# A change to a kernel

A Trainium2 kernel in raw Bass. Each change is traced through the code before it is run; then its result is given, and at the end why.

## The inputs

From the reference program:

~~~python
D_MODEL = 1024
BATCH = 1
SEQ = 256
DEPTH = 1
CHUNK = 64
HEAD_DIM = 64
N_RWKV_HEADS = 8
N_FOX_HEADS = 8
D_RWKV = N_RWKV_HEADS * HEAD_DIM
D_FOX = N_FOX_HEADS * HEAD_DIM
D_MIX = D_RWKV + D_FOX
DECAY_LORA = 64
AAA_LORA = 64
GATE_LORA = 128
R_OFF = 0
K_OFF = D_RWKV
V_OFF = 2 * D_RWKV
WD_OFF = 3 * D_RWKV
AD_OFF = WD_OFF + DECAY_LORA
GD_OFF = AD_OFF + AAA_LORA
RWKV_COLS = GD_OFF + GATE_LORA
FOX_COLS = 4 * D_FOX + N_FOX_HEADS
D_IN = RWKV_COLS + FOX_COLS
Q_BLOCK = 128
N_EXPERTS = 32
TOP_K = 4
D_EXPERT = D_MODEL
SWIGLU_ALPHA = 1.702
SWIGLU_LIMIT = 7.0
EXPERT_BLOCK = 256
NORM_EPS = 1e-6
GN_EPS = 64e-5
N_MOD = 6
kernel_name = 'hybrid_rwkv7_fox_moe_adaln_block'
_drawn_inputs = setup_inputs
def setup_inputs(seed: int = 0):
    key = jax.random.key(seed)
    ks = jax.random.split(key, 32)
    f32 = jnp.float32
    L = DEPTH
    nrm = lambda k, shape, s: jax.random.normal(k, shape, f32) * s
    gain = lambda k, shape: 1.0 + 0.05 * jax.random.normal(k, shape, f32)
    return {
        'x': nrm(ks[0], (BATCH, SEQ, D_MODEL), 1.0),
        'c': nrm(ks[1], (BATCH, D_MODEL), 1.0),
        'w_ada': nrm(ks[2], (L, D_MODEL, N_MOD * D_MODEL), D_MODEL ** -0.5),
        'b_ada': nrm(ks[3], (L, N_MOD * D_MODEL), 0.02),
        'norm1_g': gain(ks[4], (L, D_MODEL)),
        'w_in': nrm(ks[5], (L, D_MODEL, D_IN), D_MODEL ** -0.5),
        'mu_shift': jax.random.uniform(ks[6], (L, RWKV_COLS), f32),
        'w0': jax.random.uniform(ks[7], (L, D_RWKV), f32, -6.0, -1.0),
        'w2': nrm(ks[8], (L, DECAY_LORA, D_RWKV), 0.5 * DECAY_LORA ** -0.5),
        'a0': nrm(ks[9], (L, D_RWKV), 0.5),
        'a2': nrm(ks[10], (L, AAA_LORA, D_RWKV), AAA_LORA ** -0.5),
        'g2': nrm(ks[11], (L, GATE_LORA, D_RWKV), GATE_LORA ** -0.5),
        'k_k': 0.85 + nrm(ks[12], (L, D_RWKV), 0.05),
        'k_a': gain(ks[13], (L, D_RWKV)),
        'r_k': nrm(ks[14], (L, N_RWKV_HEADS, HEAD_DIM), 0.1),
        'gn_w': gain(ks[15], (L, D_RWKV)),
        'gn_b': nrm(ks[16], (L, D_RWKV), 0.02),
        'b_f': jax.random.uniform(ks[17], (L, N_FOX_HEADS), f32, 1.0, 5.0),
        'q_norm_g': gain(ks[18], (L, HEAD_DIM)),
        'k_norm_g': gain(ks[19], (L, HEAD_DIM)),
        'o_norm_g': gain(ks[20], (L, HEAD_DIM)),
        'w_out': nrm(ks[21], (L, D_MIX, D_MODEL), D_MIX ** -0.5),
        'norm2_g': gain(ks[22], (L, D_MODEL)),
        'w_router': nrm(ks[23], (L, D_MODEL, N_EXPERTS), D_MODEL ** -0.5),
        'b_router': nrm(ks[24], (L, N_EXPERTS), 0.01),
        'w_gate_up': nrm(ks[25], (L, N_EXPERTS, D_MODEL, 2 * D_EXPERT), D_MODEL ** -0.5),
        'b_gate_up': nrm(ks[26], (L, N_EXPERTS, 2 * D_EXPERT), 0.02),
        'w_down': nrm(ks[27], (L, N_EXPERTS, D_EXPERT, D_MODEL), D_EXPERT ** -0.5),
        'b_down': nrm(ks[28], (L, N_EXPERTS, D_MODEL), 0.02),
        'final_g': gain(ks[29], (D_MODEL,)),
    }
def setup_inputs(seed=0):
    import zlib
    import numpy as np
    out = dict(_drawn_inputs(seed))
    spreads = {}
    factors = {'gn_w': 2.972,
     'gn_b': 4.077,
     'q_norm_g': 4.365,
     'k_norm_g': 4.3,
     'b_router': 3.106,
     'b_gate_up': 6.822,
     'b_down': 8.0}
    for name, (base, spread) in spreads.items():
        noise = np.random.default_rng([zlib.crc32(name.encode()), seed]).standard_normal(out[name].shape)
        drawn = base * np.exp(spread * noise) if base else spread * noise
        out[name] = jnp.asarray(drawn.astype(out[name].dtype))
    for name, factor in factors.items():
        out[name] = (out[name] * factor).astype(out[name].dtype)
    return out
~~~

## The kernel

This version passes the check below. Parts that the changes do not touch are left out, as marked.

~~~python
import concourse.bass as bass
from concourse import mybir
from contextlib import ExitStack
F32 = mybir.dt.float32
F32R = mybir.dt.float32r
I32 = mybir.dt.int32
I8 = mybir.dt.int8
U32 = mybir.dt.uint32
ALU = mybir.AluOpType
ACT = mybir.ActivationFunctionType
AX = mybir.AxisListType
P = 128
D = 1024
KT = D // P
T = 256
TT = T // P
# ... lines 17 to 23 left out
NE = 32
TOPK = 4
CT = 4
CAP = P // CT
NQ = D // CT
# ... lines 29 to 48 left out
ALPHA = 1.702
# ... lines 50 to 57 left out
def build(nc, x, c, w_ada, b_ada, norm1_g, w_in, mu_shift, w0, w2, a0, a2, g2, k_k, k_a, r_k, gn_w,
# ... lines 59 to 61 left out
    with ctx:
        sems = {}
        def S(name):
            if name not in sems:
                sems[name] = ctx.enter_context(nc.semaphore(name))
            return sems[name]
# ... lines 68 to 79 left out
        both = Region((nc.sbuf_base + 63) // 64 * 64)
        raw = both("raw", [P, RING, KT, NC])
        ident = both("ident", [P, P])
        items = both("items", [1, NI + 3], I32)
        n_items = both("n_items", [1, 2], I32)
        last_item = both("last_item", [1, NE], I32)
        first_item = both("first_item", [1, NE + 1], I32)
# ... lines 87 to 92 stand in the diff
        xT = moe("xT", [P, 2, CT, CAP])
        aT = moe("aT", [P, 4, 2, CAP])
        xg = moe("xg", [P, NQ])
        evy = moe("evy", [P, NQ])
        gatehot = moe("gatehot", [P, TT, CT, CAP])
        gated = moe("gated", [P, 4, 2, CAP])
        sig = gated
        gate2q = moe("gate2q", [P, NQ])
        ups = moe("ups", [P, 4, 2, CAP])
# ... lines 102 to 104 left out
        scat = moe("scat", [P, T])
        onehot = moe("onehot", [P, TT, CAP])
        bias_i = moe("bias_i", [P, 4, 4])
        spare = moe("spare", [P, 1])
        dn2 = [place(f"dn2_{u}", [P, 2 * D], F32, base + n * SLOT)[0] for u, n in enumerate((19, 21, 25))]
        def at_slot(n, name, shape, dt=F32, off=0):
            return place(name, shape, dt, base + n * SLOT + off)[0]
# ... lines 112 to 115 left out
        x_sb = at_slot(4, "x_sb", [P, TT, D])
# ... lines 117 to 164 left out
        yinv = at_slot(11, "yinv", [P, T], off=3072)
# ... lines 166 to 172 left out
        ones = tail("ones", [P, P])
# ... lines 174 to 178 left out
        hsum = tail("hsum", [P, CAP])
# ... lines 180 to 185 left out
        csw = tail("csw", [P, KT, CAP + NROWS - 1])
        sumsel = tail("sumsel", [P, NROWS])
        rowv = at_slot(16, "rowv", [NROW, P])
        xsq = at_slot(8, "xsq", [P, TT, D])
        csil = tail("csil", [P, KT])
# ... lines 191 to 203 left out
        ysq = at_slot(22, "ysq", [P, NF, T])
        mix_r = at_slot(23, "mix_r", [P, NF, T])
# ... lines 206 to 212 stand in the diff
        h2T = at_slot(12, "h2T", [P, KT, T])
        bgu = at_slot(14, "bgu", [NE, 2 * D])
        wr = at_slot(0, "wr", [P, KT, NE])
        bdn = at_slot(1, "bdn", [P, D])
        rt = Region(base + 2 * SLOT)
        brt = rt("brt", [P, NE])
# ... lines 219 to 240 left out
        ss2 = rt("ss2", [P, 3])
        shcol = rt("shcol", [P, KT])
        shprod = rt("shprod", [P, KT, NE])
        shw = rt("shw", [P, NE])
        rs2 = rt("rs2", [P, 2])
        assert rt.at <= base + 4 * SLOT
        x1q = at_slot(16, "x1q", [P, D])
        gate2 = at_slot(8, "gate2", [P, D])
# ... lines 249 to 252 left out
        mod_d = nc.dram_tensor("mod_rows", [4 * D], F32, kind="Internal").ap()
        cum_d = nc.dram_tensor("cum_rows", [NH * T], F32, kind="Internal").ap()
        bank = [ctx.enter_context(nc.psum_tensor(f"bank{i}", [P, NC], F32)) for i in range(8)]
# ... lines 256 to 300 left out
        def pairs(b, at=0):
            first = at + b // 2 * 2 * P + b % 2
            return slice(first, first + 2 * P - 1, 2)
        def halves(half):
            return slice(half * HD, half * HD + HD), slice((1 - half) * HD, (1 - half) * HD + HD)
        def tile_of(h):
            return h // 2, slice(HD * (h % 2), HD * (h % 2) + HD)
# ... lines 308 to 311 left out
        def _(sp):
            sp.dma_start(x_sb[:, :, :], x[0].rearrange("(t p) n -> p t n", p=P)).then_inc(S("x_in"), 16)
            for n, (kind, j) in enumerate(stream):
# ... lines 315 to 323 left out
            for cc in range(KT):
# ... lines 325 to 329 left out
            for n, u in enumerate((0, 2)):
                sp.wait_ge(S("half_used"), n + 1)
                load_dn(sp, 0, u, 0)
# ... lines 333 to 339 stand in the diff
                load_gu(sp, 1, u, 1)
            load_dn(sp, 1, 2, 1)
            def next_gu(e, before, p):
                for u in range(KT):
# ... lines 344 to 366 left out
            for n in range(2 * TT):
                t, cols = n // 2, slice(n % 2 * NC, (n % 2 + 1) * NC)
# ... lines 369 to 372 left out
        def _(pool):
            made = [0]
            def step(ins):
                made[0] += 1
                ins.then_inc(S("pool_step"), 1)
                pool.wait_ge(S("pool_step"), made[0])
# ... lines 379 to 385 left out
            g.memset(ones[:, :], 1.0).then_inc(S("consts"), 1)
# ... lines 387 to 400 left out
            g.tensor_tensor(center[:, :], center[:, :], ident[:, :], ALU.add).then_inc(S("consts"), 1)
# ... lines 402 to 410 left out
            for half in range(2):
                rows = slice(half * HD, half * HD + HD)
                step(g.tensor_copy(levd[rows, :, :], lev[rows, 0:len(LEVELS) - 1, rows]))
                step(g.tensor_copy(levdT[rows, :, :], levT[rows, 0:len(LEVELS) - 1, rows]))
            g.iota(slots[:, :], pattern=[[1, CAP]], base=1, channel_multiplier=0,
                   allow_small_or_imprecise_dtypes=True).then_inc(S("consts"), 1)
            g.memset(LR[:, :, :, :], 0.0).then_inc(S("LR_zero"), 1)
            for t in (Td, TdT):
                g.tensor_copy(t[:, :, :], identd[:, :].unsqueeze(1).to_broadcast([P, NU, BLK])).then_inc(S("T_ident"), 1)
# ... lines 420 to 424 left out
            for part in range(4):
                hs = slice(2 * part, 2 * part + 2)
                mask = causal[:, :].unsqueeze(1).to_broadcast([P, 2, P])
                step(g.tensor_tensor(cumm[:, hs, :], cumb[:, hs, 0:P], mask, ALU.add))
                g.tensor_tensor(cumb[:, hs, P:T], cumb[:, hs, P:T], mask, ALU.add).then_inc(S("tiles_ready"), 1)
                pool.wait_ge(S("tiles_ready"), part + 1)
            pool.wait_ge(S("p_mm"), INT)
            g.memset(TF[HD:P, :, 0:HD], 0.0).then_inc(S("tiles_ready"), 1)
            pool.wait_ge(S("tiles_ready"), 5)
            pool.wait_ge(S("y_mm"), 3)
            pool.dma_start(x1[:, :, :], x[0].rearrange("(t p) n -> p t n", p=P)).then_inc(S("late_in"), 16)
            pool.wait_ge(S("s_ev"), NH)
# ... lines 437 to 449 stand in the diff
            pool.dma_start(gate2[:, :], mod_d[3 * D:4 * D].partition_broadcast(P)).then_inc(S("late2_in"), 16)
            pool.dma_start(bgu[:, :], b_gate_up[0]).then_inc(S("late2_in"), 16)
# ... lines 452 to 455 left out
            step(g.iota(least[:, :], pattern=[[CAP, MAXB]], base=0, channel_multiplier=0,
                        allow_small_or_imprecise_dtypes=True))
# ... lines 458 to 474 stand in the diff
                if not isinstance(i, int):
                    pool.wait_ge(S("st_mm"), i)
                for t in range(TT):
                    ins = g.tensor_tensor(gatehot[:, t, :, :], onehot[:, t, :].unsqueeze(1).to_broadcast([P, CT, CAP]),
                                          gates[:, t, bass.ds(e_i, 1)].unsqueeze(2).to_broadcast([P, CT, CAP]),
                                          ALU.mult)
                ins.then_inc(S("gatehot_ready"), 1)
# ... lines 482 to 488 left out
        def _(act_e):
            a = nc.scalar
            nrows = 0
            for name, src in (('c', c[0]), ('norm1_g', norm1_g[0]), ('mu_shift', mu_shift[0]), ('w0', w0[0]),
                              ('a0', a0[0]), ('k_k', k_k[0]), ('k_a', k_a[0]), ('gn_w', gn_w[0]),
                              ('gn_b', gn_b[0]), ('b_ada', b_ada[0, 0:2 * D])):
# ... lines 495 to 515 left out
            act_e.wait_ge(S("ms_ready"), 1)
            a.activation(rs[:, :], ss[:, :], ACT.Sqrt).then_inc(S("rms_ready"), 1)
# ... lines 518 to 520 left out
            a.activation(first4[:, :], bank[4][:, :], ACT.Copy).then_inc(S("quarters_ready"), 1)
            act_e.wait_ge(S("modc_ready"), 1)
            for k in range(4):
                act_e.wait_ge(S("xnT"), k // 2 + 1)
                a.activation(hT[:, k, :], bank[k // 2][:, (k % 2) * T:(k % 2) * T + T], ACT.Identity,
                             bias=modc[:, k:k + 1], scale=modc[:, 8 + k:9 + k]).then_inc(S("hT_ready"), 1)
# ... lines 527 to 549 left out
            def root(t, cols, k):
                act_e.wait_ge(S("hms"), k)
                a.activation(t[:, 0:cols], t[:, 0:cols], ACT.Sqrt).then_inc(S("hrms"), 1)
# ... lines 553 to 566 left out
            a.activation(e_b[:, :, :], dtmp[:, :, :], ACT.Exp, scale=-1.0).then_inc(S("exps"), 1)
# ... lines 568 to 573 left out
            a.activation(logd[:, :, P:T], dtmp[:, :, P:T], ACT.Exp, scale=-1.0).then_inc(S("exps"), 1)
# ... lines 575 to 580 left out
            a.activation(mid4[:, :], bank[4][:, :], ACT.Copy).then_inc(S("quarters_ready"), 1)
            act_e.wait_ge(S("tm_src"), 3)
            act_e.dma_start(brows[:, :], b_ada[0, 2 * D:].rearrange("(r n) -> r n", n=NC)).then_inc(S("brows_in"), 16)
            def take_tm(n):
# ... lines 585 to 588 left out
                a.activation(dst, src, ACT.Copy).then_inc(S("tm_ev"), 1)
# ... lines 590 to 598 left out
            for cc in range(TT):
                act_e.wait_ge(S("mv_mm"), cc + 1)
                dst = MVA[:, :, 0, :] if cc else MV0[:, :].rearrange("p (h v) -> p h v", h=NH)
                a.activation(dst, bank[2 + cc][:, :].rearrange("p (h v) -> p h v", h=NH), ACT.Copy).then_inc(S("mv_ev"), 1)
            take_tile(23)
            root(qkinv, 2 * T, 2)
            def take_x(s):
# ... lines 606 to 609 left out
                a.activation(XT_[rows, s % 2, :], bank[4][rows, :], ACT.Copy).then_inc(S("x_ev"), 1)
# ... lines 611 to 629 left out
            def take_prT(h):
# ... lines 631 to 633 left out
                a.activation(prT[:, h % 2, :], bank[5][:, 0:3 * P], ACT.Copy).then_inc(S("prT_ready"), 1)
# ... lines 635 to 641 left out
            a.activation(last8[:, :], bank[3][:, :], ACT.Copy).then_inc(S("quarters_ready"), 1)
            take_prT(3)
            for n, (dst, b) in enumerate(((TMV0[:, :], 4), (TMA[:, 0:4, :, :].rearrange("p h a v -> p (h a v)"), 6),
                                          (TMA[:, 4:8, :, :].rearrange("p h a v -> p (h a v)"), 7))):
                act_e.wait_ge(S("tx_mm"), n + 1)
                a.activation(dst, bank[b][:, :], ACT.Copy).then_inc(S("tx_ev"), 1)
# ... lines 648 to 650 left out
            a.activation(Z1[:, :, :], bank[4][:, 0:T].rearrange("p (m v) -> p m v", m=NF), ACT.Copy)\
             .then_inc(S("z_ev"), 1)
            for t in range(2):
                act_e.wait_ge(S("y_mm"), 2 + t)
                a.activation(yT[:, 2 * t:2 * t + 2, :], bank[(7, 4)[t]][:, :].rearrange("p (m t) -> p m t", m=2),
                             ACT.Copy).then_inc(S("yT_ready"), 1)
            take_prT(5)
            soften(6)
            for t in range(2):
# ... lines 660 to 670 stand in the diff
            act_e.wait_ge(S("o_mm"), NH)
            for t in range(2):
                a.activation(osq[:, 2 * t:2 * t + 2, :], bank[2 + t][:, :].rearrange("p (m t) -> p m t", m=2),
                             ACT.Square).then_inc(S("osq"), 1)
            root(oinv, T, 4)
# ... lines 676 to 682 stand in the diff
                a.activation(rs2[:, t:t + 1], ss2[:, t:t + 1], ACT.Sqrt).then_inc(S("rms_ready"), 1)
            act_e.wait_ge(S("x1_ready"), 2)
            a.activation(x1q[:, :], x1[:, 0, :], ACT.Square, accum_out=ss2[:, 0:1]).then_inc(S("ss_ready"), 1)
            root2(0)
# ... lines 687 to 705 stand in the diff
                act_e.wait_ge(S("gu_mm"), 8 * i + 8)
                act_e.wait_ge(S("turned"), i + 1)
                a.activation(evg[:, :], bank[0][:, :], ACT.Copy).then_inc(S("gu_ev"), 1)
# ... lines 709 to 720 stand in the diff
                act_e.wait_ge(S("gate_ready"), i + 1)
                a.activation(sig[:, :, :, :], gated[:, :, :, :], ACT.Silu, scale=ALPHA).then_inc(S("sig_ready"), 1)
            def item(i):
# ... lines 724 to 737 stand in the diff
            with act_e.Fori(0, NE // 2 - 1) as q:
                after = act_e.value_load(first_item[0:1, bass.ds(2 * q, 1)], min_val=0, max_val=NI)
# ... lines 740 to 753 left out
            a.activation(spare[:, :], ident[:, 0:1], ACT.Sqrt)
            act_e.wait_ge(S("scattered"), after + 1)
            def square(n):
                t, cols = n // 2, slice(n % 2 * NC, (n % 2 + 1) * NC)
                a.activation(yq[:, cols], bank[4 + n][:, :], ACT.Square, accum_out=ss3[:, n:n + 1]).then_inc(S("ss_ready"), 1)
            def root3(t):
                act_e.wait_ge(S("ms_ready"), 4 + t)
                a.activation(rs3[:, t:t + 1], ss3[:, 2 * t:2 * t + 1], ACT.Sqrt).then_inc(S("rms_ready"), 1)
# ... lines 762 to 769 left out
        def _(dve):
            v = nc.vector
            made = [0]
            def step(ins):
                made[0] += 1
                ins.then_inc(S("dve_step"), 1)
                dve.wait_ge(S("dve_step"), made[0])
# ... lines 777 to 779 left out
            def stt(out_, in0, s, in1, op0, op1):
                return v.scalar_tensor_tensor(out=out_, in0=in0, scalar=s, in1=in1, op0=op0, op1=op1)
# ... lines 782 to 788 left out
            ts(ss[:, :], ss[:, :], 1.0 / D, NORM_EPS, ALU.mult, ALU.add).then_inc(S("ms_ready"), 1)
            dve.wait_ge(S("rms_ready"), 1)
# ... lines 791 to 799 left out
            v.tensor_copy(hback[:, :].rearrange("p (h c) -> p h c", h=2),
                          sumsel[:, 0:2].unsqueeze(2).to_broadcast([P, 2, HD])).then_inc(S("hback_ready"), 1)
# ... lines 802 to 891 left out
            def take_lr(us):
                for u in us:
                    dve.wait_ge(S("lr_mm"), u + 1)
                    b = bank[4 + u % 4][:, :].rearrange("p (a b t) -> p a (b t)", a=2, b=2)
                    v.copy_predicated(LR[:, u, :, :].rearrange("p (a b) t -> p a (b t)", a=2),
                                      lrmask[:, :, :].rearrange("p b t -> p (b t)").unsqueeze(1)
                                      .to_broadcast([P, 2, 2 * P]), b).then_inc(S("lr_ev"), 1)
# ... lines 899 to 956 left out
            def weigh(h):
# ... lines 958 to 962 left out
                dve.wait_ge(S("tiles_ready"), h // 2 + 1)
# ... lines 964 to 1007 left out
            ts(yinv[:, :], bank[6][:, 0:T], 1.0 / HD, GN_EPS, ALU.mult, ALU.add).then_inc(S("hms"), 1)
# ... lines 1009 to 1029 left out
            dve.wait_ge(S("late_in"), 16 * 7)
            step(stt(scale2[:, :], scale2[:, :], 1.0, n2g[:, :], ALU.add, ALU.mult))
            for t in range(TT):
                tt(h2[:, t, :], x1[:, t, :], scale2[:, :], ALU.mult)
            step(tt(n2g[:, :], gate1[:, :], scale2[:, :], ALU.mult))
            step(tt(shprod[:, :, :], shprod[:, :, :], shcol[:, :].unsqueeze(2).to_broadcast([P, KT, NE]), ALU.mult))
            v.tensor_reduce(shw[:, :], shprod[:, :, :].rearrange("p k e -> p e k"), AX.X, ALU.add).then_inc(S("shw_ready"), 1)
            def add_router_rows(n):
                t, j = n // 2, n % 2
                cols = slice(j * NC, (j + 1) * NC)
                dve.wait_ge(S("wo_mm"), n + 1)
                step(tt(xtmp[:, 0, :], bank[WO_BANK[n]][:, :], n2g[:, cols], ALU.mult))
                tt(h2[:, t, cols], h2[:, t, cols], xtmp[:, 0, :], ALU.add).then_inc(S("h2p_ready"), 1)
                dve.wait_ge(S("h2p_ready"), n + 1)
            def add_mix(n):
                t, j = n // 2, n % 2
# ... lines 1046 to 1056 stand in the diff
            add_router_rows(2)
            dve.wait_ge(S("ss_ready"), TT + 1)
# ... lines 1059 to 1079 stand in the diff
            step(i)
            for t in range(TT):
# ... lines 1082 to 1087 left out
            tt(texp[:, :, :], top8[:, :, 0:TOPK], top8[:, :, 0:1].to_broadcast([P, TT, TOPK]), ALU.subtract)\
                .then_inc(S("tdiff"), 1)
            for t in range(TT):
                i = tt(gk[:, t, :, :], iota_e[:, :].unsqueeze(1).to_broadcast([P, TOPK, NE]),
                       idxf[:, t, 0:TOPK].unsqueeze(2).to_broadcast([P, TOPK, NE]), ALU.is_equal)
# ... lines 1093 to 1097 left out
            step(v.reciprocal(tsum[:, :], tsum[:, :]))
            step(tt(texp[:, :, :], texp[:, :, :], tsum[:, :].unsqueeze(2).to_broadcast([P, TT, TOPK]), ALU.mult))
            for t in range(TT):
                i = tt(gk[:, t, :, :], gk[:, t, :, :],
                       texp[:, t, :].unsqueeze(2).to_broadcast([P, TOPK, NE]), ALU.mult)
# ... lines 1103 to 1107 left out
            step(tt(ge[:, :, :], bank[2][:, 2 * NE:3 * NE].unsqueeze(1).to_broadcast([P, MAXB, NE]),
                    least[:, :].unsqueeze(2).to_broadcast([P, MAXB, NE]), ALU.is_gt))
            step(v.tensor_reduce(nblk[:, :], ge[:, :, :].rearrange("p j e -> p e j"), AX.X, ALU.add))
            step(v.tensor_tensor_scan(binc[:, :], ones[:, 0:NE], nblk[:, :], 0.0, ALU.mult, ALU.add))
            step(tt(bexc[:, :], binc[:, :], nblk[:, :], ALU.subtract))
            step(stt(pos[:, :, :], bexc[:, :].unsqueeze(1).to_broadcast([P, TT, NE]), float(CAP),
                     bank[2][:, 0:TT * NE].rearrange("p (t e) -> p t e", t=TT), ALU.mult, ALU.add))
            step(stt(pos[:, :, :], pos[:, :, :], 1.0, sel[:, :, :], ALU.add, ALU.mult))
# ... lines 1116 to 1123 stand in the diff
            ts(last_item[:, :], binc[0:1, :], -1.0, None, ALU.add).then_inc(S("items_ready"), 1)
            ts(n_items[:, :], binc[0:1, NE - 1:NE].to_broadcast([1, 2]), float(-NE), None, ALU.add).then_inc(S("items_ready"), 1)
            v.memset(first_item[:, 0:1], 0).then_inc(S("items_ready"), 1)
            v.tensor_copy(first_item[:, 1:NE + 1], binc[0:1, :]).then_inc(S("items_ready"), 1)
            dve.wait_ge(S("bias_T"), 1)
            bT = bank[1][:, :].rearrange("p (s e) -> p s e", e=NE)
            for j in range(4):
# ... lines 1131 to 1141 stand in the diff
                    self.i, self.at = i, {}
                def step(self, name, ins):
                    self.at[name] = len(self.at) + 1
                    ins.then_inc(S("item_step"), 1)
                def wait(self, name):
                    dve.wait_ge(S("item_step"), self.i * K + self.at[name])
            def select(i):
                e_i = dve.value_load(items[0:1, bass.ds(i + 1, 1)], min_val=0, max_val=NE - 1)
                for t in range(TT):
                    ins = ts(onehot[:, t, :], slots[:, :], pos[:, t, bass.ds(e_i, 1)], None, ALU.is_equal)
                ins.then_inc(S("onehot_ready"), 1)
            def pick_tokens(i, body):
                body.step("slots", ts(slots[:, :], slots[:, :], float(CAP), None, ALU.add))
# ... lines 1155 to 1162 left out
            turned = bank[2][:, :].rearrange("p (b j c) -> p b j c", b=4, j=4)
            def join(i, body):
                dve.wait_ge(S("turned"), i + 2)
                body.wait("bias")
                body.step("gate", tt(gated[:, :, :, :], turned[:, :, 0:2, :],
                                     bias_i[:, :, 0:2].unsqueeze(3).to_broadcast([P, 4, 2, CAP]), ALU.add))
                body.wait("gate")
                ts(gated[:, :, :, :], gated[:, :, :, :], LIMIT, None, ALU.min).then_inc(S("gate_ready"), 1)
                tt(ups[:, :, :, :], turned[:, :, 2:4, :],
                   bias_i[:, :, 2:4].unsqueeze(3).to_broadcast([P, 4, 2, CAP]), ALU.add).then_inc(S("tr_ev"), 1)
# ... lines 1173 to 1180 left out
            def take_y(i):
                dve.wait_ge(S("dn_mm"), 4 * i + 4)
                dve.wait_ge(S("scattered"), i + 1)
                tt(evy[:, :], bank[1][:, 0:NQ], gate2q[:, :], ALU.mult).then_inc(S("y_ev"), 1)
            def item(i):
                body = Body(i)
                pick_tokens(i, body)
                pick_bias(i, body)
                if not isinstance(i, int):
# ... lines 1190 to 1195 stand in the diff
            with dve.Fori(1, n_it) as i:
                item(i)
# ... lines 1198 to 1200 left out
            def mean(t):
                dve.wait_ge(S("ss_ready"), 2 * TT + 1 + 2 * t + 2)
                step(ts(ss3[:, 2 * t:2 * t + 1], ss3[:, 2 * t:2 * t + 1], 1.0 / D, NORM_EPS, ALU.mult, ALU.add))
# ... lines 1204 to 1210 stand in the diff
                dve.wait_ge(S("ss_ready"), 2 * TT + 2 + n)
                stt(yo[:, t, cols], bank[4 + n][:, :], rs3[:, t:t + 1], fg[:, cols], ALU.mult, ALU.mult)\
# ... lines 1213 to 1222 left out
        def _(pe):
            mm, tr = nc.tensor.matmul, nc.tensor.transpose
            pe.wait_ge(S("consts"), 1)
            pe.wait_ge(S("rows_in"), 16 * NROWDMA)
            tr(bank[5][:, 0:NROW], rowv[:, :], ident[0:NROW, 0:NROW]).then_inc(S("rowsT"), 1)
            def ada_rows(j, row, first, last_, b=4):
                n = where[('ada', j)]
                pe.wait_ge(*loaded(n))
                for half in range(2):
                    for q in range(CT):
                        k = CT * half + q
                        i = mm(bank[b][q * CAP:(q + 1) * CAP, :], csw[:, k, NROWS - 1 - row:NROWS - 1 - row + CAP],
                               raw[:, slot_of(n), k, :], start=first and half == 0, stop=last_ and half == 1)
                i.then_inc(S("ada_used"), 1)
            def turn_x(pair):
                for k in (2 * pair, 2 * pair + 1):
                    for t in range(TT):
                        pe.wait_ge(S("xn_ready"), t + 1)
                        i = tr(bank[k // 2][:, (k % 2) * T + t * P:(k % 2) * T + (t + 1) * P],
# ... lines 1242 to 1496 left out
            pe.wait_ge(S("tiles_ready"), 5)
# ... lines 1498 to 1542 left out
            mm(bank[0][0:NROWS, :], ident[0:NROWS, 0:NROWS], brows[:, :], start=False, stop=True).then_inc(S("mod_mm"), 1)
# ... lines 1544 to 1547 left out
            back_heads(yinv, 0, (6, 0), 14)
# ... lines 1549 to 1567 left out
            back_heads(oinv, 0, (1, 5), 17)
            mix_out(3, 0).then_inc(S("half_used"), 1)
# ... lines 1570 to 1579 stand in the diff
                for k in range(KT):
                    if k % 4 == 0:
                        pe.wait_ge(S("h2T_ready"), 2 * t + k // 4 + 1)
                    i = mm(bank[6][:, t * NE:(t + 1) * NE], h2T[:, k, t * P:(t + 1) * P], wr[:, k, :],
                           start=(k == 0), stop=(k == KT - 1))
                return i
            def open_out(n):
                pe.wait_ge(S("x1_ready"), n + 1)
                i = mm(bank[4 + n][:, :], ident[:, :], x1[:, n // 2, n % 2 * NC:(n % 2 + 1) * NC], start=True, stop=False)
                return i
            for n in range(3):
                mix_out(n, 1).then_inc(S("wo_mm"), 1)
            turn_h2(0, 0)
            turn_h2(0, 1)
# ... lines 1594 to 1612 stand in the diff
            mm(bank[2][:, 2 * NE:3 * NE], ones[:, :], sel[:, 1, :], start=False, stop=True)
            mm(bank[2][:, 0:NE], stri[:, :], sel[:, 0, :], start=True, stop=True)
# ... lines 1615 to 1623 stand in the diff
                           start=True, stop=True)
            i.then_inc(S("gT_mm"), 1)
            def gather(i):
                pe.wait_ge(S("onehot_ready"), i + 1)
                if not isinstance(i, int):
                    pe.wait_ge(S("xT_ready"), i)
                    pe.wait_ge(S("scat_ready"), i)
                for t in range(TT):
                    for j in range(CT):
                        g = mm(bank[3][j * CAP:(j + 1) * CAP, 0:NQ], onehot[:, t, :],
                               h2[:, t, j * NQ:(j + 1) * NQ], start=t == 0, stop=t == TT - 1)
                g.then_inc(S("xg_mm"), 1)
            def turn_tokens(i):
                pe.wait_ge(S("xg_ready"), i + 1)
                for b in range(NQ // P):
                    g = tr(bank[3][:, b * P:(b + 1) * P], xg[:, b * P:(b + 1) * P], ident[:, :])
                g.then_inc(S("xT_mm"), 1)
            def turn_gates(i):
                pe.wait_ge(S("gatehot_ready"), i + 1)
                pe.wait_ge(S("xg_ready"), i + 2)
                for t in range(TT):
                    g = tr(bank[3][:, T + t * P:T + (t + 1) * P],
                           gatehot[:, t, :, :].rearrange("p j c -> p (j c)"), ident[:, :])
                g.then_inc(S("st_mm"), 1)
            def gate_up(i, u, p, q):
                pe.wait_ge(S(f"gu_loaded{u}_{p}"), 16 * (q + 1))
                if u == 0:
                    pe.wait_ge(S("xT_ready"), i + 1)
                    pe.wait_ge(S("gu_ev"), i + 1)
                for j in range(CT):
# ... lines 1654 to 1656 left out
            def down(i, p, q):
                pe.wait_ge(S("aT_ready"), i + 1)
                pe.wait_ge(S("y_ev"), i + 1)
                for u in range(4):
                    pe.wait_ge(dn_in(u, p), 16 * (q + 1) if u < 3 else 16 * (2 * q + p + 1))
                    for k in (2 * u, 2 * u + 1):
                        for j in range(CT):
                            at = (k % 2) * D + j * NQ
                            g = mm(bank[1][j * CAP:(j + 1) * CAP, 0:NQ], aT[:, k % 4, k // 4, :],
                                   dn_slab(u, p)[:, at:at + NQ], start=k == 0, stop=k == KT - 1)
                    g.then_inc(S("dn_mm"), 1)
            def turn(i):
                pe.wait_ge(S("gu_ev"), i + 2)
                pe.wait_ge(S("tr_ev"), i + 1)
                for b in range(4):
                    g = tr(bank[2][:, b * P:(b + 1) * P], evg[:, pairs(b)], ident[:, :])
                g.then_inc(S("turned"), 1)
            def scatter(i):
                pe.wait_ge(S("y_ev"), i + 2)
                pe.wait_ge(S("scat_ready"), i + 2)
# ... lines 1677 to 1680 left out
            def scatter_part(part, last_):
                for j in range(CT):
                    t = (j + part) % TT
                    rows = slice(j * CAP, (j + 1) * CAP)
                    o = bank[4 + 2 * t + j // 2][:, (j % 2) * NQ:(j % 2 + 1) * NQ]
# ... lines 1686 to 1700 stand in the diff
                    rows = slice(q * NE, (q + 1) * NE)
# ... lines 1702 to 1707 stand in the diff
                    e, first = 2 * q + p, after
                    after = pe.value_load(first_item[0:1, bass.ds(e + 1, 1)], min_val=0, max_val=NI)
                    with pe.Fori(first, after) as i:
                        for u in range(KT):
# ... lines 1712 to 1723 left out
def kernel(**inputs):
# ... lines 1725 to 1733 left out
    args.append(nc.dram_tensor("out", (1, T, D), F32, kind="ExternalOutput").ap())
# ... lines 1735 to 1740 left out
~~~

## The check

Each version is built for the chip and then run in the instruction-level simulator with its race detector on. The run must end, and the outputs must be finite and agree with the reference within bounds. A version can fail by a data race, a semaphore race, a deadlock, NaN or inf, wrong values, a read of memory that it has not written, or a refusal by the build. The simulator fills memory that was never written with NaN and refuses most reads of bytes that still belong to an earlier tile.

## Change 1, to the kernel above

~~~diff
--- before.py
+++ after.py
@@ -87,6 +87,7 @@
         pos = both("pos", [P, TT, NE])
         gates = both("gates", [P, TT, NE])
         slots = both("slots", [P, CAP])
+        shT = both("shT", [P, 2, CT])
         base = both.at
         SLOT = 4096
         moe = Region(base + 23 * SLOT)
@@ -206,7 +207,7 @@
         yT = at_slot(21, "yT", [P, NF, T])
         x1 = at_slot(4, "x1", [P, TT, D])
         gate1 = at_slot(6, "gate1", [P, D])
-        shift2 = at_slot(9, "shift2", [P, D])
+        shrow = at_slot(9, "shrow", [KT, P])
         scale2 = at_slot(8, "scale2", [P, D])
         n2g = at_slot(7, "n2g", [P, D])
         h2 = at_slot(10, "h2", [P, TT, D])
@@ -333,7 +334,7 @@
             for j, u in enumerate((1, 3)):
                 sp.wait_ge(*used(NS - 2 + j))
                 load_dn(sp, 0, u, 0)
-            free = {17: (S("wo_mm"), 4), 6: (S("x1_ready"), 4), 8: (S("h2_ready"), TT + 1), 14: (S("bias_T"), 1),
+            free = {17: (S("wo_mm"), 4), 6: (S("x1_ready"), 4), 8: (S("tiles_ready"), 7), 14: (S("bias_T"), 1),
                     12: (S("router_mm"), 1), 4: (S("x1_taken"), 1), 0: (S("init_mm"), 1), 2: (S("items_ready"), 5)}
             for u, n in enumerate(ODD):
                 sp.wait_ge(*free[n])
@@ -437,13 +438,14 @@
             pool.dma_start(n2g[:, :], norm2_g[0].partition_broadcast(P)).then_inc(S("late_in"), 16)
             pool.dma_start(wr[:, :, :], wview(w_router[0])).then_inc(S("late2_in"), 16)
             pool.wait_ge(S("mod_out"), 16)
-            for n, t in enumerate((gate1, scale2, shift2)):
-                row = (0, 2, 1)[n]
+            for n, t in enumerate((gate1, scale2)):
+                row = (0, 2)[n]
                 pool.dma_start(t[:, :], mod_d[row * D:(row + 1) * D].partition_broadcast(P))\
                     .then_inc(S("late_in"), 16)
             for q in range(CT):
                 pool.dma_start(bdn[q * NE:(q + 1) * NE, :], b_down[0]).then_inc(S("late2_in"), 16)
             pool.dma_start(brt[:, :], b_router[0].partition_broadcast(P)).then_inc(S("late2_in"), 16)
+            pool.dma_start(shrow[:, :], mod_d[D:2 * D].rearrange("(r p) -> r p", p=P)).then_inc(S("late_in"), 16)
             pool.dma_start(shcol[:, :], mod_d[D:2 * D].rearrange("(p k) -> p k", p=P)).then_inc(S("late_in"), 16)
             pool.dma_start(shprod[:, :, :], w_router[0].rearrange("(p k) e -> p k e", p=P)).then_inc(S("late_in"), 16)
             pool.wait_ge(S("shw_ready"), 1)
@@ -458,17 +460,6 @@
             g.memset(least[:, 0:1], -1.0).then_inc(S("consts"), 1)
             g.iota(iota_p[:, :], pattern=[[0, 1]], base=-1, channel_multiplier=1,
                    allow_small_or_imprecise_dtypes=True).then_inc(S("consts"), 1)
-            pool.wait_ge(S("late2_in"), 16 * 8)
-            step(g.tensor_tensor(bdn[:, :], bdn[:, :], gate2[:, :], ALU.mult))
-            for j in range(CT):
-                rows = slice(j * CAP, (j + 1) * CAP)
-                ins = g.tensor_scalar(gate2q[rows, :], gate2[rows, j * NQ:(j + 1) * NQ], 1.0 / ALPHA, None, ALU.mult)
-                if j < CT - 1:
-                    step(ins)
-            ins.then_inc(S("tiles_ready"), 1)
-            pool.wait_ge(S("tiles_ready"), 6)
-            pool.wait_ge(S("h2_ready"), 2)
-            g.tensor_tensor(h2[:, 1, :], h2[:, 1, :], shift2[:, :], ALU.add).then_inc(S("h2_ready"), 1)
             def weigh(i):
                 e_i = pool.value_load(items[0:1, bass.ds(i + 1, 1)], min_val=0, max_val=NE - 1)
                 pool.wait_ge(S("onehot_ready"), i + 1)
@@ -660,11 +651,11 @@
                 act_e.wait_ge(S("sums_mm"), 12 + t)
                 src = bank[(7, 4)[t]][:, :].rearrange("p (m t) -> p m t", m=2)
                 a.activation(ysq[:, 2 * t:2 * t + 2, :], src, ACT.Square).then_inc(S("ysq_ready"), 1)
+            root(yinv, T, 3)
             act_e.wait_ge(S("mod_mm"), 1)
             a.activation(mrows[:, :], bank[0][0:NROWS, :], ACT.Copy).then_inc(S("mrows_ready"), 1)
             act_e.wait_ge(S("mrows_ready"), 1)
             act_e.dma_start(mod_d.rearrange("(r n) -> r n", n=NC), mrows[:, :]).then_inc(S("mod_out"), 16)
-            root(yinv, T, 3)
             take_prT(6)
             soften(7)
             take_prT(7)
@@ -676,7 +667,7 @@
             def take_h2(t, n):
                 act_e.wait_ge(S("h2_T"), 2 * t + n + 1)
                 a.activation(h2T[:, 4 * n:4 * n + 4, t * P:(t + 1) * P],
-                             bank[(0, 1, 5, 0)[2 * t + n]][:, :].rearrange("p (k t) -> p k t", k=4), ACT.Copy)\
+                             bank[(0, 1, 0, 1)[2 * t + n]][:, :].rearrange("p (k t) -> p k t", k=4), ACT.Copy)\
                  .then_inc(S("h2T_ready"), 1)
             def root2(t):
                 act_e.wait_ge(S("ms_ready"), 2 + t)
@@ -687,19 +678,28 @@
             act_e.wait_ge(S("ss_ready"), TT + 1)
             take_h2(0, 0)
             take_h2(0, 1)
+            def scale_rows(t):
+                act_e.wait_ge(S("rms_ready"), 3 + 2 * t)
+                act_e.wait_ge(S("h2_T"), 2 * t + 2)
+                act_e.wait_ge(S("h2p_ready"), 2 * t + 2)
+                a.activation(h2[:, t, :], h2[:, t, :], ACT.Copy, scale=rs2[:, t:t + 1]).then_inc(S("h2_ready"), 1)
             act_e.wait_ge(S("x1_ready"), 3)
             a.activation(x1q[:, 0:NC], x1[:, 1, 0:NC], ACT.Square, accum_out=ss2[:, 1:2]).then_inc(S("ss_ready"), 1)
             take_h2(1, 0)
+            scale_rows(0)
             take_h2(1, 1)
             act_e.wait_ge(S("x1_ready"), 4)
             a.activation(x1q[:, NC:D], x1[:, 1, NC:D], ACT.Square, accum_out=ss2[:, 2:3]).then_inc(S("ss_ready"), 1)
-            root2(1)
-            act_e.wait_ge(S("rms_ready"), 4)
-            act_e.wait_ge(S("h2_T"), 4)
-            act_e.wait_ge(S("h2p_ready"), 4)
-            a.activation(h2[:, 1, :], h2[:, 1, :], ACT.Copy, scale=rs2[:, 1:2]).then_inc(S("h2_ready"), 1)
+            act_e.wait_ge(S("ms_ready"), 3)
+            a.activation(rs2[:, 1:2], ss2[:, 1:2], ACT.Sqrt).then_inc(S("rms_ready"), 1)
+            scale_rows(1)
             act_e.wait_ge(S("tdiff"), 1)
             a.activation(texp[:, :, :], texp[:, :, :], ACT.Exp).then_inc(S("texp_ready"), 1)
+            act_e.wait_ge(S("late2_in"), 16 * 8)
+            for j in range(CT):
+                rows = slice(j * CAP, (j + 1) * CAP)
+                i = a.activation(gate2q[rows, :], gate2[rows, j * NQ:(j + 1) * NQ], ACT.Copy, scale=1.0 / ALPHA)
+            i.then_inc(S("tiles_ready"), 1)
             act_e.wait_ge(S("gT_mm"), 1)
             a.activation(gT[:, :], bank[3][:, 0:T], ACT.Copy).then_inc(S("gT_ready"), 1)
             def take_gu(i):
@@ -709,12 +709,9 @@
             def take_xg(i):
                 act_e.wait_ge(S("xg_mm"), i + 1)
                 a.activation(xg[:, :], bank[3][:, 0:NQ], ACT.Copy).then_inc(S("xg_ready"), 1)
-            def take_xT(i):
-                act_e.wait_ge(S("xT_mm"), i + 1)
-                a.activation(xT[:, :, :, :].rearrange("p b q c -> p (b q c)"), bank[3][:, 0:T], ACT.Copy)\
-                 .then_inc(S("xT_ready"), 1)
             def take_scat(i):
                 act_e.wait_ge(S("st_mm"), i + 1)
+                act_e.wait_ge(S("xT_ready"), i + 2)
                 act_e.wait_ge(S("scattered"), i + 1)
                 a.activation(scat[:, :], bank[3][:, T:2 * T], ACT.Copy).then_inc(S("scat_ready"), 1)
             def sigmoid(i):
@@ -724,14 +721,12 @@
                 take_gu(i)
                 take_xg(i + 1)
                 sigmoid(i)
-                take_xT(i + 1)
                 take_scat(i)
             def last_slab(e, after):
                 act_e.wait_ge(S("dn_mm"), 4 * after)
                 load_dn(act_e, e + 1, 3, 0)
             act_e.wait_ge(S("moe_free"), 1)
             take_xg(0)
-            take_xT(0)
             act_e.wait_ge(S("init_mm"), 1)
             act_e.wait_ge(S("items_ready"), 5)
             a.activation(sig[:, 0, 0, 0:1], ident[:, 0:1], ACT.Silu)
@@ -1046,11 +1041,6 @@
                 cols = slice(j * NC, (j + 1) * NC)
                 step(tt(xtmp[:, 1, :], bank[WO_BANK[n]][:, :], gate1[:, cols], ALU.mult))
                 tt(x1[:, t, cols], x1[:, t, cols], xtmp[:, 1, :], ALU.add).then_inc(S("x1_ready"), 1)
-            def shift_rows(t):
-                dve.wait_ge(S("h2_T"), 2 * t + 2)
-                dve.wait_ge(S("h2p_ready"), 2 * t + 2)
-                stt(h2[:, t, :], h2[:, t, :], rs2[:, t:t + 1], shift2[:, :], ALU.mult, ALU.add)\
-                    .then_inc(S("h2_ready"), 1)
             for n in range(2):
                 add_router_rows(n)
                 add_mix(n)
@@ -1059,21 +1049,25 @@
             ts(ss2[:, 0:1], ss2[:, 0:1], 1.0 / D, NORM_EPS, ALU.mult, ALU.add).then_inc(S("ms_ready"), 1)
             add_mix(2)
             dve.wait_ge(S("rms_ready"), 2)
-            step(v.reciprocal(rs2[:, 0:1], rs2[:, 0:1]))
-            shift_rows(0)
+            v.reciprocal(rs2[:, 0:1], rs2[:, 0:1]).then_inc(S("rms_ready"), 1)
+            dve.wait_ge(S("late2_in"), 16 * 8)
+            tt(bdn[:, :], bdn[:, :], gate2[:, :], ALU.mult).then_inc(S("tiles_ready"), 1)
             add_router_rows(3)
             add_mix(3)
+            dve.wait_ge(S("x1_ready"), 4)
+            v.memset(evy[:, :], 0.0).then_inc(S("turned"), 1)
+            v.memset(scat[:, :], 0.0).then_inc(S("scat_ready"), 1)
             dve.wait_ge(S("ss_ready"), TT + 2)
             step(ts(ss2[:, 1:2], ss2[:, 1:2], 1.0 / D, NORM_EPS, ALU.mult, ALU.add))
-            dve.wait_ge(S("late2_in"), 16 * 8)
             dve.wait_ge(S("consts"), 6)
             dve.wait_ge(S("shw_mm"), 1)
-            step(tt(shw[:, :], bank[1][:, 0:NE], brt[:, :], ALU.add))
+            v.tensor_copy(shT[:, :, :], bank[5][:, NE:NE + KT].rearrange("p (q b) -> p b q", b=2))
+            step(tt(shw[:, :], bank[5][:, 0:NE], brt[:, :], ALU.add))
             dve.wait_ge(S("ss_ready"), TT + 3)
             stt(ss2[:, 1:2], ss2[:, 2:3], 1.0 / D, ss2[:, 1:2], ALU.mult, ALU.add).then_inc(S("ms_ready"), 1)
-            dve.wait_ge(S("rms_ready"), 3)
+            dve.wait_ge(S("rms_ready"), 4)
             v.reciprocal(rs2[:, 1:2], rs2[:, 1:2]).then_inc(S("rms_ready"), 1)
-            dve.wait_ge(S("rms_ready"), 4)
+            dve.wait_ge(S("rms_ready"), 5)
             dve.wait_ge(S("router_mm"), 1)
             for t in range(TT):
                 i = stt(logits[:, t, :], bank[6][:, t * NE:(t + 1) * NE], rs2[:, t:t + 1], shw[:, :], ALU.mult, ALU.add)
@@ -1116,8 +1110,12 @@
             for t in range(TT):
                 i = ts(onehot[:, t, :], slots[:, :], pos[:, t, 0:1], None, ALU.is_equal)
             i.then_inc(S("onehot_ready"), 1)
-            v.memset(evy[:, :], 0.0).then_inc(S("turned"), 1)
-            v.memset(scat[:, :], 0.0).then_inc(S("scat_ready"), 1)
+            def take_xT(i):
+                dve.wait_ge(S("xT_mm"), i + 1)
+                tt(xT[:, :, :, :].rearrange("p b q c -> p (b q) c"),
+                   bank[3][:, 0:T].rearrange("p (b q c) -> p (b q) c", b=2, q=CT),
+                   shT[:, :, :].rearrange("p b q -> p (b q)").unsqueeze(2).to_broadcast([P, 2 * CT, CAP]), ALU.add)\
+                    .then_inc(S("xT_ready"), 1)
             step(ts(icmp[:, :], binc[:, :], iota_p[:, 0:1], None, ALU.is_le))
             step(v.tensor_reduce(isum[:, :], icmp[:, :], AX.X, ALU.add))
             ts(isum[:, :], isum[:, :], float(NE - 1), None, ALU.min).then_inc(S("sel_ready"), 1)
@@ -1131,11 +1129,12 @@
                 i = ts(biasT[:, :, :, j].rearrange("p e b -> p b e"), bT[:, 4 * j:4 * j + 4, :], float(j // 2),
                        None, ALU.add)
             i.then_inc(S("biasT_ready"), 1)
+            take_xT(0)
             dve.wait_ge(S("rank_mm"), 2)
             v.tensor_copy(items[:, :], bank[2][0:1, 3 * P:3 * P + NI + 3]).then_inc(S("items_ready"), 1)
             dve.wait_ge(S("items_ready"), 5)
             dve.wait_ge(S("biasT_ready"), 1)
-            dve.wait_ge(S("tiles_ready"), 6)
+            dve.wait_ge(S("tiles_ready"), 7)
             K = KSTEPS
             class Body:
                 def __init__(self, i):
@@ -1190,6 +1189,7 @@
                     take_y(i - 1)
                 join(i, body)
                 act(i, body)
+                take_xT(i + 1)
                 assert len(body.at) == K
             n_it = dve.value_load(n_items[0:1, 0:1], min_val=0, max_val=NI - NE) + NE
             item(0)
@@ -1204,7 +1204,7 @@
                 stt(ss3[:, 2 * t:2 * t + 1], ss3[:, 2 * t + 1:2 * t + 2], 1.0 / D, ss3[:, 2 * t:2 * t + 1], ALU.mult, ALU.add)\
                     .then_inc(S("ms_ready"), 1)
             def invert(t):
-                dve.wait_ge(S("rms_ready"), 5 + t)
+                dve.wait_ge(S("rms_ready"), 6 + t)
                 step(v.reciprocal(rs3[:, t:t + 1], rs3[:, t:t + 1]))
             def finish(n):
                 t, cols = n // 2, slice(n % 2 * NC, (n % 2 + 1) * NC)
@@ -1570,10 +1570,10 @@
             pe.wait_ge(S("mixf_ready"), 3)
             def turn_h2(t, n):
                 pe.wait_ge(S("h2p_ready"), 2 * t + n + 1)
-                if t and n:
-                    pe.wait_ge(S("h2T_ready"), 1)
+                if t:
+                    pe.wait_ge(S("h2T_ready"), n + 1)
                 for k in range(4):
-                    i = tr(bank[(0, 1, 5, 0)[2 * t + n]][:, k * P:(k + 1) * P],
+                    i = tr(bank[(0, 1, 0, 1)[2 * t + n]][:, k * P:(k + 1) * P],
                            h2[:, t, (4 * n + k) * P:(4 * n + k + 1) * P], ident[:, :])
                 i.then_inc(S("h2_T"), 1)
             def route(t):
@@ -1594,19 +1594,21 @@
             mix_out(3, 1).then_inc(S("wo_mm"), 1)
             turn_h2(1, 0)
             pe.wait_ge(S("shw_ready"), 1)
-            pe.wait_ge(S("h2T_ready"), 2)
-            mm(bank[1][:, 0:NE], ones[:, :], shw[:, :], start=True, stop=True).then_inc(S("shw_mm"), 1)
+            pe.wait_ge(S("late_in"), 16 * 7)
+            tr(bank[5][:, NE:NE + KT], shrow[:, :], ident[0:KT, 0:KT])
+            mm(bank[5][:, 0:NE], ones[:, :], shw[:, :], start=True, stop=True).then_inc(S("shw_mm"), 1)
             route(0)
             turn_h2(1, 1)
-            pe.wait_ge(S("h2T_ready"), 3)
-            open_out(1)
+            open_out(0)
             route(1).then_inc(S("router_mm"), 1)
             pe.wait_ge(S("late2_in"), 16 * 8)
-            pe.wait_ge(S("ms_ready"), 3)
+            pe.wait_ge(S("h2T_ready"), 4)
             for r in range(16):
                 i = tr(bank[1][:, r * NE:(r + 1) * NE], bgu[:, pairs(r % 4, r // 4 * NC)], ident[0:NE, 0:NE])
             i.then_inc(S("bias_T"), 1)
-            open_out(0)
+            pe.wait_ge(S("tdiff"), 1)
+            open_out(1)
+            open_out(2)
             pe.wait_ge(S("sel_ready"), 1)
             pe.wait_ge(S("consts"), 6)
             mm(bank[2][:, 2 * NE:3 * NE], ones[:, :], sel[:, 0, :], start=True, stop=False)
@@ -1615,9 +1617,8 @@
             mm(bank[2][:, NE:2 * NE], ones[:, :], sel[:, 0, :], start=True, stop=False)
             mm(bank[2][:, NE:2 * NE], stri[:, :], sel[:, 1, :], start=False, stop=True)\
                 .then_inc(S("rank_mm"), 1)
+            open_out(3).then_inc(S("x1_taken"), 1)
             pe.wait_ge(S("sel_ready"), 2)
-            open_out(2)
-            open_out(3).then_inc(S("x1_taken"), 1)
             for t in range(TT):
                 for q in range(CT):
                     i = mm(bank[3][q * NE:(q + 1) * NE, t * P:(t + 1) * P], gates[:, t, :], ident[:, :],
@@ -1686,15 +1687,14 @@
                     g = mm(o, scat[rows, t * P:(t + 1) * P], evy[rows, :], start=False, stop=last_)
                 return g
             pe.wait_ge(S("moe_free"), 1)
-            pe.wait_ge(S("h2_ready"), TT + 1)
+            pe.wait_ge(S("h2_ready"), TT)
             pe.wait_ge(S("gT_ready"), 1)
             gather(0)
             pe.wait_ge(S("sel_ready"), 3)
             mm(bank[2][0:1, 3 * P:4 * P], isum[:, 0:1], ident[:, :], start=True, stop=True).then_inc(S("rank_mm"), 1)
             turn_tokens(0)
             pe.wait_ge(S("gT_ready"), 1)
-            pe.wait_ge(S("biasT_ready"), 1)
-            pe.wait_ge(S("tiles_ready"), 6)
+            pe.wait_ge(S("tiles_ready"), 7)
             for t in range(TT):
                 for half in range(NOUT):
                     q = 2 * t + half
@@ -1702,6 +1702,7 @@
                     mm(bank[4 + q][:, :], gT[rows, t * P:(t + 1) * P], bdn[rows, half * NC:(half + 1) * NC],
                        start=False, stop=False).then_inc(S(("gu_ev", "y_ev", "tr_ev", "init_mm")[q]), 1)
             pe.wait_ge(S("items_ready"), 4)
+            pe.wait_ge(S("biasT_ready"), 1)
             with pe.Fori(0, NE // 2) as q:
                 after = pe.value_load(first_item[0:1, bass.ds(2 * q, 1)], min_val=0, max_val=NI)
                 for p in range(2):
~~~

### Trace

1. Hunks in order.
- `shT` [P,2,4] is new, 32 bytes. `shrow` [8,128] in slot 9 replaces `shift2`.
- SP: slab 8 waits `tiles_ready` 7.
- Pool: loads `shrow`; its `bdn`, `gate2q` and `h2` shift work is removed.
- ACT: `root(yinv,T,3)` moves ahead of the mod rows. `take_h2` banks become (0,1,0,1). `scale_rows` scales both halves. ACT writes `gate2q`. `take_xT` leaves ACT, and `take_scat` waits `xT_ready`.
- DVE: `shift_rows` goes; a `bdn` multiply, early `evy`/`scat` memsets, `shT`, `shw` from bank 5, `take_xT` and new `rms_ready` counts come in.
- PE: `turn_h2` banks, `shrow` transpose, `open_out` order and waits on 7 change.

2. `late_in` count. The loads are x1, n2g, gate1, scale2, shrow, shcol, shprod: 7 of 16, so `16 * 7` means all landed. `late2_in` is wr, four bdn, brt, gate2, bgu: 8. Both totals match their waits.

3. `rms_ready`. Increments are 1 `rs`, 2 `root2(0)`, 3 DVE reciprocal of column 0, 4 ACT Sqrt of column 1, 5 DVE reciprocal, 6 and 7 `root3`. Can 3 and 4 swap? ACT's `scale_rows(0)` waits 3 before it issues the Sqrt, so they cannot. `scale_rows(1)` waits 5, DVE waits 4 and then 5, and `invert` waits 6+t.

4. `tiles_ready`. Pool gives 1 to 5. DVE's `bdn` multiply gives 6 and ACT's `gate2q`, which waits `tdiff`, gives 7, and every later waiter asks for 7. Could one arrive before Pool's 5? Both wait `late2_in` 128, and Pool issues `gate2` only after its own wait for 5.

5. Slots 8 and 9 for SP. The slab overwrites `gate2` and `shrow`. `gate2` is read by DVE's `bdn` multiply and by ACT's four `gate2q` activations, the last of which increments. `shrow` is read by PE's `tr(bank[5][:, NE:NE + KT], ...)`. ACT's `gate2q` follows `tdiff`, which follows DVE's waits on `shw_mm` and `router_mm`, both later than that transpose on PE. Ordered. `shrow` is written by the DMA under its own name, and PE waits `late_in`.

6. `h2`. ACT overwrites row tile 0 after `h2_T` 2 and `h2p_ready` 2, and tile 1 after 4 and 4: the transposes have read and DVE has written. `h2_ready` now totals 2, and `gather(0)` waits TT=2. The removed Pool wait on `h2_ready` 2 guarded only the removed addition.

7. Does the shift land on the right feature? The transpose gives bank 5 [p,k] = shift[128k+p]. `"p (q b) -> p b q"` gives k=2q+b. `gather` puts feature 256j+n in block j; with n=128b+p the transposed column is (b,j,c). The feature is 128(2j+b)+p, a match. Unused slots now hold the shift rather than 0, but their `gatehot` columns are 0 and the values are finite.

8. Bank 5. The transpose fills columns 32 to 39, then the matmul with `start=True` fills 0 to 31. Start clears the bits of the bank, not its data, as the Trainium skill's PSUM page states, and nothing accumulates there. DVE reads one PSUM operand at a time after `shw_mm`. `open_out(1)` overwrites it only after `tdiff`, which follows both DVE reads.

9. Banks 0 and 1. `turn_h2(1,0)` waits `h2T_ready` 1 and `(1,1)` waits 2, the matching `take_h2` copies. The `bgu` transposes into bank 1 wait `h2T_ready` 4. Bank 1 no longer holds `shw`, so dropping `ms_ready` 3 there is covered.

10. `open_out(0)` now writes bank 4 after `turn_h2(1,1)`, before DVE is known to have finished `add_mix(3)`. Is bank 4 `WO_BANK[3]`? `turn_h2(1,1)` waits `h2p_ready` 4, and DVE issues `add_mix(2)` before that, waiting its bank read through `step`. So tiles 0 to 2 are read. Only tile 3's bank would be exposed, and the `WO_BANK` values are left out. `open_out(2)` in bank 6 waits `tdiff`, after the logits read. `open_out(3)` waits `x1_ready` 4.

11. Early memsets. `evy` lies in slot 23 (xT, aT, xg, evy at 1024 bytes each), over `mix_r`. `mix_r` is read by `mix_out`, whose last increment `wo_mm` 4 is waited in `add_router_rows(3)` before the memset. `scat`'s exact address depends on left-out lines. The counts `turned` 1 and `scat_ready` 1 are still DVE's.

12. `gate2q` on ACT: four 32-partition activations with an immediate scale, starts at 0, 32, 64 and 96, in SBUF. ScalarE is FIFO and the last one increments. It follows ACT's waits on `tdiff` and `late2_in`, so its slot is no less free. `bdn` on DVE has two SBUF inputs, both starting at partition 0.

13. `take_xT(0)` on DVE waits `xT_mm` 1. PE reaches it after `onehot_ready`, `gT_ready`, `sel_ready` 3 and ACT's `xg_ready` 1. DVE gave its share of these earlier, and PE's `biasT_ready` wait is after `turn_tokens(0)`. No cycle among the printed lines; the source of `moe_free` is left out.

14. Loop trip i, say 0. ACT: `take_gu(0)`, `take_xg(1)`, `sigmoid(0)`, then `take_scat(0)` waiting `xT_ready` 2. DVE: `join(0)`, `act(0)`, `take_xT(1)`. DVE needs `sig_ready`, given before ACT blocks, so there is no cycle. Middle trip 5: `take_xT(6)` needs `xT_mm` 7, and `take_scat(5)` needs `xT_ready` 7. The last trip still produces one token turn ahead, as ACT formerly consumed. Overwriting `xT` follows `turned` i+2, hence `gate_up(i)`. The two reads of bank 3 by ACT and DVE are kept apart by the new wait in `take_scat`.

15. `shT` is copied without an increment, but the next `step` on DVE waits a later completion on the FIFO engine, long before `take_xT(0)`.

16. `root(yinv,T,3)` before the mod copy. Does `hms` 3 need `mod_out` or `mrows_ready`? DVE's `late_in` wait is after `hms` 3, and `mod_mm` does not need `hrms` 3 in the printed lines. Some PE lines between are left out; no printed line forms a cycle.

17. Weighing: counts, layout and loop waits agree. The riskiest new access is `open_out(0)` into bank 4. It is closed by `h2p_ready` 4 unless bank 4 holds output tile 3, which would be a race. The forecast is a pass with that reservation.

Verdict before the run: it passes the check (chance of passing: 66 in 100).

### Result

The version passed the check. It also gave the right result on a Trainium2 chip.

## Why change 1 passed

A near version failed with a data race:

~~~text
PsumBankConflict: PSUM bank conflict (core 0): Activation READ(bank3) and the earlier DVE READ(bank3) both use PSUM bank 3, partitions 0-31, and nothing orders them: the earlier instruction is DVE instruction #305 and engine Activation is only synchronized with DVE instructions through #301.
Prior Instruction I-2092 : DVE TensorTensor wait:S[xT_mm]>=2 out=[dt.float32@xT_59_set:[[256, 128], [1, 256]]] in=[dt.float32@bank3_set:[[512, 128], [1, 256]], dt.float32@shT_58_set:[[8, 128], [1, 8], [0, 32]]] op=AluOpType.add  update:S[xT_ready]++1
[cut]
~~~

From that version to this one:

~~~diff
--- before.py
+++ after.py
@@ -712,4 +712,5 @@
             def take_scat(i):
                 act_e.wait_ge(S("st_mm"), i + 1)
+                act_e.wait_ge(S("xT_ready"), i + 2)
                 act_e.wait_ge(S("scattered"), i + 1)
                 a.activation(scat[:, :], bank[3][:, T:2 * T], ACT.Copy).then_inc(S("scat_ready"), 1)
~~~

The change moves `take_xT` from ACT to DVE while `take_scat` stays on ACT. Both read bank 3 on all partitions: `bank[3][:, 0:T]` and `bank[3][:, T:2 * T]`. The columns are disjoint. The rule comes from the skill's PSUM page and is what the message enforces: two engines may not touch one bank × 32-partition quadrant at once, read against read included.

Before the change both reads were on ACT, `take_xT(i + 1)` ahead of `take_scat(i)`, so queue order kept them apart. Now `act_e.wait_ge(S("xT_ready"), i + 2)` does. DVE's read increments `xT_ready`, and `take_xT(i + 1)` brings it to i+2, so ACT starts after that read has completed. The next `gather` waits for both `xT_ready` and `scat_ready`.

The near version lacks only this line. `st_mm` reports PE's work, and `scattered` does not report this DVE read. Its message shows DVE I-2092, a TensorTensor waiting for `xT_mm` >= 2, hence `take_xT(1)`, against an Activation read of bank3, partitions 0-31; DVE #305 lies beyond #301, the last that ACT was synchronized with. The ACT instruction is not printed; it is likely `take_scat(0)`. On a chip the near version was not run; the skill page says that colliding readers mostly get wrong data.

The trace in hindsight. Step 14 decided it: `take_scat(5)` needs `xT_ready` 7, that is i+2, and the two bank 3 reads are "kept apart by the new wait in `take_scat`". The near run confirms that closure. Step 17 ranked `open_out(0)` into bank 4 as the riskiest access and passed over the bank 3 pair. Step 10 rested on the left-out `WO_BANK` values, step 11 on the unseen address of `scat`, step 13 on the left-out source of `moe_free`, and step 16 on left-out PE lines. The pass settles these doubts for the run version: no race on bank 4, no deadlock. The order of `turn_gates` and `turn_tokens` in the PE loop is left out, and no step examined PE's writes to bank 3 beside DVE's read.

To carry over. When one of two evacuations of a PSUM bank moves to another engine, the queue order between them is lost. Check for a wait that shows the earlier of the two reads complete before the later one starts, even when both only read and their columns are disjoint.
